# A change to a kernel

A Trainium2 kernel in raw Bass. Each change is traced through the code before it is run; then its result is given, and at the end why.

## The inputs

From the reference program:

~~~python
D_MODEL = 1024
BATCH = 1
SEQ = 256
DEPTH = 1
SB_HEADS = 8
SB_HEAD_DIM = 64
MLA_HEADS = 8
QK_NOPE_DIM = 64
QK_ROPE_DIM = 32
V_HEAD_DIM = 64
Q_LORA_RANK = 256
KV_LORA_RANK = 128
SB_WIDTH = SB_HEADS * SB_HEAD_DIM
MLA_WIDTH = MLA_HEADS * V_HEAD_DIM
D_MIX = SB_WIDTH + MLA_WIDTH
IN_COLS = 3 * SB_WIDTH + Q_LORA_RANK + KV_LORA_RANK + QK_ROPE_DIM
D_FF = 2816
CONV_WIDTH = 3
PLE_DIM = 256
Q_BLOCK = 128
ROPE_THETA = 10000.0
NORM_EPS = 1e-6
MAX_POS_OFFSET = 4096
CHUNK = 64
D_MIX_2 = D_MODEL
C_CONV = D_MIX_2 // 4
CONV_WIDTH_2 = 31
N_HEADS = 8
HEAD_DIM = 64
D_ATT = N_HEADS * HEAD_DIM
D_Q_LAT = 256
D_KV_LAT = 128
IDX_HEADS = 8
IDX_DIM = 64
TOPK_MAX = 256
C_POOL = D_MIX_2 // 4
POOL_WINDOWS = (2, 4, 8, 16)
POOL_GROUP = C_POOL // 4
N_GROUPS = 4
EXPERTS_PER_GROUP = 8
N_EXPERTS = N_GROUPS * EXPERTS_PER_GROUP
D_EXPERT = 512
MOE_BLOCK = 128
EPS = 1e-6
IN_SPLITS = (C_CONV, C_CONV, D_Q_LAT, D_KV_LAT, IDX_HEADS * IDX_DIM, IDX_DIM, IDX_HEADS, C_POOL)
def setup_inputs(seed=0):
    out = dict(first_inputs(seed))
    for name, value in second_inputs(seed + 1).items():
        if name != "x":
            out[name + "_2"] = value
    return out
def setup_inputs(seed=0):
    import zlib
    import numpy as np
    out = dict(_drawn_inputs(seed))
    spreads = {}
    factors = {'conv_b': 6.183,
     'g_ple_gate': 5.526,
     'b_ple_gate': 8.0,
     'norm1_g_2': 8.0,
     'conv_b_2': 52.749,
     'conv_ln_g_2': 8.0,
     'conv_ln_b_2': 50.986,
     'q_norm_g_2': 8.0,
     'kv_norm_g_2': 8.0,
     'w_uq_2': 3.159,
     'w_uk_2': 3.061,
     'pool_scale_2': 5.623,
     'norm2_g_2': 5.33,
     'router_g_b_2': 8.0,
     'router_e_b_2': 8.0}
    for name, (base, spread) in spreads.items():
        noise = np.random.default_rng([zlib.crc32(name.encode()), seed]).standard_normal(out[name].shape)
        drawn = base * np.exp(spread * noise) if base else spread * noise
        out[name] = __import__('jax').numpy.asarray(drawn.astype(out[name].dtype))
    for name, factor in factors.items():
        out[name] = (out[name] * factor).astype(out[name].dtype)
    return out
~~~

## The kernel

This version passes the check below. Parts that the changes do not touch are left out, as marked.

~~~python
import math
import concourse.bass as bass
from concourse import mybir
from contextlib import ExitStack
import numpy as np
F32 = mybir.dt.float32
F32R = mybir.dt.float32r
I32 = mybir.dt.int32
ALU = mybir.AluOpType
ACT = mybir.ActivationFunctionType
AX = mybir.AxisListType
S = 256
# ... lines 13 to 16 left out
BIG = 1e30
GONE = -3.4e38
# ... lines 19 to 37 left out
class Queue:
    def __init__(self, sem, serial=False):
        self.sem, self.count, self.items, self.serial = sem, 0, [], serial
    def __call__(self, fn, *waits, inc=1):
        if self.serial and self.count:
            waits += ((self.sem, self.count),)
        waits = tuple(list(w) if isinstance(w, list) else w for w in waits)
        self.items.append((waits, fn, self.sem if inc else None, 1))
        self.count += 1 if inc else 0
        return (self.sem, self.count)
    def dma(self, fn, sem, value, *waits):
        self.items.append((waits, fn, sem, 16))
        return (sem, value)
    def emit(self, eng):
        seen = {}
        def wait(w):
# ... lines 54 to 59 left out
            sem, v = w
            if v > seen.get(id(sem), 0):
                eng.wait_ge(sem, v)
                seen[id(sem)] = v
        for waits, fn, sem, by in self.items:
# ... lines 65 to 67 left out
            if sem is not None:
                ins.then_inc(sem, by)
def build(nc, A, out):
    with ExitStack() as ctx:
        def sb(name, shape, dt=F32):
            return ctx.enter_context(nc.sbuf_tensor(name, shape, dt))
        def sem(name):
            return ctx.enter_context(nc.semaphore(name))
        ring = sb("ring", [128, RING * SLOT])
        xT = sb("xT", [128, 2048])
# ... lines 78 to 80 left out
        sq = sb("sq", [128, 2048])
        yT = sb("yT", [128, 2048])
        with nc.sbuf_tensor("fr", [128, 17408], F32R) as fr:
            pass
        ar = sb("ar", [128, 17408])
        cols = sb("cols", [128, NCOLS])
        con = sb("con", [128, NCON])
        flag = sb("flag", [128, 1], I32)
        rb = sb("rb", [128, 2, S])
        sd = sb("sd", [128, 2, S])
        misc = sb("misc", [128, 304])
        ps = ctx.enter_context(nc.psum_tensor("ps", [128, 8, 512], F32))
        pe, act, dve = (Queue(sem(f"s_{n}")) for n in ("pe", "act", "dve"))
        pool = Queue(sem("s_pool"), serial=True)
        sp = Queue(None)
        s_ring = [sem(f"s_ring{i}") for i in range(RING)]
        s_out = sem("s_out")
        def load(name, dst, src, *waits):
            return sp.dma(lambda e: e.dma_start(dst, src), sem(f"s_{name}"), 16, *waits)
# ... lines 100 to 105 left out
        def tile(buf, k, o=0):
            return buf[:, o + k * S:o + (k + 1) * S]
        def bank(b, lo=0, hi=512):
            return ps[:, b, lo:hi]
# ... lines 110 to 112 left out
        class Slot:
            def __init__(self, src, n, extra=None):
                if extra is not None:
                    name, places, waits = extra
                    self.i, self.parts, s_, lo = None, [], sem(f"s_{name}"), 0
# ... lines 118 to 130 left out
            def ap(self, lo, n):
                if self.i is None:
                    for a, b, m in self.parts:
                        if a <= lo and lo + n <= b:
                            return m[:, lo - a:lo - a + n]
                return self.mem[:, lo:lo + n]
            def free(self, token):
                if self.i is not None:
                    freed[self.i] = token
        def stream(name, j, n=SLOT, extra=None):
            return Slot(A[name][j][:, 0:n], n, extra)
        read = [None] * 8
# ... lines 143 to 147 left out
        def mm(o, l, r, start, stop, *waits, inc=0):
            return pe(lambda e: e.matmul(o, l, r, start=start, stop=stop, skip_group_check=True), *waits, inc=inc)
        def chain(o, pairs, *waits, first=True):
            n = len(pairs)
            for k, p in enumerate(pairs):
                t = mm(o, p[0], p[1], first and k == 0, k == n - 1, list(waits) if k == 0 else None,
                       p[2] if len(p) > 2 else None, inc=int(k == n - 1))
            return t
        def a_copy(o, i, *w, scale=1.0):
            return act(lambda e: e.activation(o, i, ACT.Copy, scale=scale), *w)
        def a_fn(o, i, f, *w, **kw):
            return act(lambda e: e.activation(o, i, f, **kw), *w)
        def v_copy(o, i, *w):
            return dve(lambda e: e.tensor_copy(o, i), *w)
        def v_tt(o, a, b, op, *w):
            return dve(lambda e: e.tensor_tensor(o, a, b, op), *w)
        def v_ts(o, a, s1, s2, op0, op1, *w):
            if op1 is None:
                return dve(lambda e: e.tensor_scalar(o, a, s1, None, op0), *w)
            return dve(lambda e: e.tensor_scalar(o, a, s1, s2, op0, op1), *w)
        def v_stt(o, a, s, b, op0, op1, *w):
            return dve(lambda e: e.scalar_tensor_tensor(out=o, in0=a, scalar=s, in1=b, op0=op0, op1=op1), *w)
# ... lines 170 to 183 left out
        ident, ntri, ones = cn("ident"), cn("ntri"), cn("ones")
        eps = misc[:, 0:1]
        t_eps = dve(lambda e: e.memset(misc[:, 0:1], EPS))
        def norm_scale(src, nt, dim, which, *waits, at=0, b=None):
            t = a_fn(sq[:, at:at + nt * S], src, ACT.Square, *waits)
# ... lines 189 to 206 left out
        def token_sums(b, squares, which):
            t = group_sums(b, squares, which)
            for j in range(2):
                t2 = mm(ps[:, b, S + j:S + j + 1], sd[:, which, 128 * j:128 * j + 128], ones[:, 0:1], True, True, t, inc=j)
            return t2
        def apply_norm(dst, src, gain, nt, r, t_r, *waits, at=0):
            out_t = []
            for k in range(nt):
                out_t.append(v_stt(tile(dst, k, at), tile(src, k), gain(k), r, ALU.mult, ALU.mult, t_r, d_cols, *waits))
# ... lines 216 to 254 left out
        for name, add, dst in (("sin", 0.0, sinT), ("cos", 0.25, cosT)):
# ... lines 256 to 301 left out
        read[1] = t_rc = v_ts(rcol, ps[:, 1, 0:2], 1.0 / 128, None, ALU.mult, None, t)
# ... lines 303 to 361 left out
        mod = misc[:, 256:304]
        t_mod, part_of = [], {}
# ... lines 364 to 388 left out
        chain(bank(bq, 0, S), tiles_of(w, 0, ncol=448), w.ready, read[bq])
        t1 = chain(bank(bq, S, 512), tiles_of(w, 128, ncol=448))
        chain(bank(bk, 0, S), tiles_of(w, 256, ncol=448), read[bk])
        t2 = chain(ps[R2, bkr, 0:S], tiles_of(w, 384, ncol=448, width=64), read[bkr])
        w.free(t2)
        lat = yT
        read[bq] = t1 = v_tt(by(lat[:, 0:512], S), by(bank(bq), S), wide(rx0, 2), ALU.mult, t1, t_rx)
        read[bk] = tk = v_tt(lat[:, 512:768], bank(bk, 0, S), rx0, ALU.mult, t2)
# ... lines 397 to 400 left out
        read[bkr] = tb
# ... lines 402 to 470 left out
        read[OB[1]] = a_copy(oT[:, 512:1024], bank(OB[1]), pv_done[3])
        t_osb.append(a_fn(ar[:, 512:1024], oT[:, 512:1024], ACT.Square, read[OB[1]]))
        def softmax_heads(score_pair, mask_pair, scale, v, t_vv, bufs, small, fill=None):
# ... lines 474 to 476 left out
            def part1(i):
# ... lines 478 to 483 left out
                t1 = dve(lambda e: e.tensor_reduce(m[:, 0:2], s2[:, :, 0:128], AX.X, ALU.max), t, ptok.get(i - 2))
                t2 = dve(lambda e: e.tensor_reduce(m[:, 2:4], s2[:, :, 128:384], AX.X, ALU.max), t)
# ... lines 486 to 558 left out
        def row_scale(b, nt, at, dim, c, *waits):
            for j in range(2):
                for k in range(nt):
                    o = at + k * S + 128 * j
                    t = mm(ps[:, b, j:j + 1], sq[:, o:o + 128], ones[:, 0:1], j == 0 and k == 0, k == nt - 1, *waits,
                           inc=int(j == 1 and k == nt - 1))
            return row_root(b, dim, c, t)
        def row_root(b, dim, c, t, at=0):
            m = misc[:, c:c + 4]
            read[b] = t = a_fn(m[:, 0:2], ps[:, b, at:at + 2], ACT.Sqrt, t, t_eps, bias=eps, scale=1.0 / dim)
            return m[:, 2:4], dve(lambda e: e.reciprocal(m[:, 2:4], m[:, 0:2]), t)
        def over_rows(b, r, *waits):
            for j in range(2):
                t = mm(bank(b, 128 * j, 128 * j + 128), r[:, j:j + 1].broadcast_to([128, 128]), ident, True, True, *waits, inc=j)
            return t
        part, fac, mt, dg = misc[:, 56:60], misc[:, 72:78], yT, rb[:, 0, :]
        def token_square(j, n, src, *waits):
            i = 2 * j + n
            return a_fn(sq[:, 512 * i:512 * i + 512], src, ACT.Square, *waits, accum_out=part[:, i:i + 1])
        def token_diagonal(j, *waits, beside=None):
            t = v_tt(fac[:, j:j + 1], part[:, 2 * j:2 * j + 1], part[:, 2 * j + 1:2 * j + 2], ALU.add, *waits)
# ... lines 580 to 584 left out
        def leave(j, n, b, t, t_sq, t_mt, t_dg, *waits):
            i = 2 * j + n
            t_sq[j, n] = token_square(j, n, bank(b), t)
            def copy():
                read[b] = t_mt[j, n] = v_copy(mt[:, 512 * i:512 * i + 512], bank(b), t_sq[j, n], *waits)
# ... lines 590 to 627 left out
        XH, XL, FH, FL, WP = 0, 2048, 4096, 9728, 15360
        def split(src, hi, lo, low, *waits):
            t = a_copy(hi, src, *waits)
# ... lines 631 to 640 left out
        t_sq, t_mt, t_dg = {}, {}, {}
# ... lines 642 to 648 left out
        TB = (6, 7, 0, 1)
        tt = [to_features(j, TB, t_dg[j], t_mt[j, 0], t_mt[j, 1]) for j in range(2)]
        t_x = add_turned(TB, lambda k: col("g_post_mix", k), tt)
        sqd = [x_square(i, t_x) for i in range(4)]
# ... lines 653 to 664 left out
        read[3] = th
# ... lines 666 to 668 left out
        def activate(j, bs, t):
            bufs = []
            for half in range(2):
                b, o, yu = bs[half], 1024 * (j % 2) + 512 * half, []
                for i in range(2):
                    f = 2 * j + i + 22 * half
                    y, u = yT[:, o + S * i:o + S * i + S], ps[:, b, S * i:S * i + S]
                    t1 = a_fn(y, u, ACT.Identity, t, conv_prev[j % 2], d_cols, scale=col("conv_w", 88 + f),
                              bias=col("conv_b", f))
                    yu.append((f, y, u, t1))
                t2 = [t1, t1]
# ... lines 680 to 689 left out
            t1 = a_fn(g, g, ACT.Gelu_apprx_tanh, tg_)
            yield
            t1 = p_tt(g, g, v, ALU.mult, t1, tv_)
            yield
            t1 = split(g, fr[:, FH + 512 * j:FH + 512 * j + 512], fr[:, FL + 512 * j:FL + 512 * j + 512], p_tt, t1)
# ... lines 695 to 720 left out
        d_p = sp.dma(lambda e: e.dma_start(ar[:, pT:pT + 512], A["pT"]), sem("s_p"), 16, t_up)
        d_b = sp.dma(lambda e: e.dma_start(ar[:, brow:brow + 1024], A["brow"]), sem("s_b"), 16, t_up)
# ... lines 723 to 730 left out
        t_sq, t_mt, t_dg = {}, {}, {}
# ... lines 732 to 761 left out
        TB = (0, 1, 2, 3)
        tt = [to_features(j, TB, t_dg[j], t_mt[j, 0], t_mt[j, 1]) for j in range(2)]
# ... lines 764 to 768 left out
        sqd = [x_square(i, t_x) for i in range(4)]
        mod_slot(8)
        ZB = {(0, 0): 6, (1, 0): 7, (0, 1): 0, (1, 1): 1}
        t_gz, t_sq, t_dg = {}, {}, {}
# ... lines 773 to 803 left out
        TB = (2, 3, 6, 7)
        tt = [to_features(j, TB, t_dg[j], t_mt[j, 0], t_mt[j, 1]) for j in range(2)]
        t_x = add_turned(TB, lambda k: col("g_post_ple", k), tt)
        sqd = [x_square(i, t_x) for i in range(4)]
# ... lines 808 to 811 left out
        def modulated(part_scale, part_shift, gain):
            gc = misc[:, 64:72]
# ... lines 814 to 826 left out
        ut = ar[:, utri:utri + 128]
        t_ut = p_tt(ut, ones, ntri, ALU.add, t_x)
# ... lines 829 to 839 left out
        read[1] = tg = a_fn(gate, bank(1), ACT.Sigmoid, t, t_x)
        upad = ar[:, up:up + 572].rearrange("p (c t) -> p c t", t=286)
        read[0] = t_u = v_tt(upad[:, :, 30:286], by(bank(0), S), by(gate, S), ALU.mult, tg, t, t_z)
        acc = [ar[:, cacc + S * c:cacc + S * c + S] for c in range(2)]
        t_c = [v_ts(acc[0], upad[:, 0, 0:S], col("conv_k2", 0), col("conv_b2", 0), ALU.mult, ALU.add, t_u, d_cols)]
        for k in range(1, 31):
            t_c[0] = v_stt(acc[0], upad[:, 0, k:k + S], col("conv_k2", k), acc[0], ALU.mult, ALU.add, t_c[0])
        t_c.append(a_fn(acc[1], upad[:, 1, 0:S], ACT.Identity, t_u, d_cols, scale=col("conv_k2", 31), bias=col("conv_b2", 1)))
        t_cp = {}
        def taps(lo, hi):
            for k in range(lo, hi):
                o = ar[:, wT + S * (k % 6):wT + S * (k % 6) + S]
                t = a_fn(o, upad[:, 1, k:k + S], ACT.Copy, t_cp.get(k - 6), scale=col("conv_k2", 31 + k))
# ... lines 853 to 856 left out
        for j in range(2):
            b = 2 + j
            chain(bank(b, 0, S), tiles_of(w, 256 * j), w.ready, read[b])
            t = chain(bank(b, S, 512), tiles_of(w, 256 * j + 128))
            read[b] = a_copy(ar[:, qi + 512 * j:qi + 512 * j + 512], bank(b), t)
            t_qi.append(read[b])
            taps(11 + 8 * j, 19 + 6 * j)
        w.free(t)
        w = stream("win2", 2)
        t = chain(ps[0:72, 4, 0:S], tiles_of(w, 0, width=72), w.ready, read[4])
        ki, wit = ar[:, kiT:kiT + S], ar[64:72, wiT:wiT + S]
        a_copy(ki[0:64, :], ps[0:64, 4, 0:S], t)
        t_wt = a_copy(wit, ps[64:72, 4, 0:S], t, scale=512 ** -0.5)
        read[4] = t_ki = a_copy(ki[64:128, :], ps[0:64, 4, 0:S], t)
        wi = misc[:, 80:96]
        for j in range(2):
            t = mm(ps[:, 5, 8 * j:8 * j + 8], wit[:, 128 * j:128 * j + 128], ident[64:72, 64:72], True, True, t_wt, read[5], inc=j)
        read[5] = t_wi = a_copy(wi, ps[:, 5, 0:16], t)
        t_sc = None
        t_relu = {}
        for i in range(4):
# ... lines 878 to 883 left out
            t = a_fn(as2(rl), two(b), ACT.Relu, t, t_relu.get(i - 2))
            read[b] = read[b + 1] = t
            taps(25 + i, 26 + i)
            for par in range(2):
                h = 2 * i + par
                tn = []
                for lo, hi, c in ((0, 128, 0), (128, 384, 1)):
# ... lines 891 to 893 left out
                    if h == 0:
                        tn.append(v_ts(o, x, s_, 0.0, ALU.mult, ALU.add, t, t_wi))
                    else:
                        tn.append(v_stt(o, x, s_, o, ALU.mult, ALU.add, t, t_sc))
                t_sc = tn
            t_relu[i] = t_sc
# ... lines 900 to 902 left out
        t = dve(lambda e: e.memset(far, OUTSIDE), t_sc)
        wk = ar[:, work:work + 384]
        t = v_copy(wk, sc, t)
        tw = [t, t]
        m8 = misc[:, 96:112]
        def top_rounds(n):
            for _ in range(n):
                for c, (lo, hi) in enumerate(((0, 128), (128, 384))):
                    x, m = wk[:, lo:hi], m8[:, 8 * c:8 * c + 8]
                    tw[c] = dve(lambda e, x=x, m=m: e.max(m, x), tw[c])
                for c, (lo, hi) in enumerate(((0, 128), (128, 384))):
                    x, m = wk[:, lo:hi], m8[:, 8 * c:8 * c + 8]
                    tw[c] = dve(lambda e, x=x, m=m: e.match_replace(x, m, x, GONE), tw[c])
        top_rounds(4)
        for j in range(2):
            t1 = chain(bank(4, S * j, S * j + S), tiles_of(w, 128 + 128 * j), read[4])
        t2 = chain(bank(6, 0, S), tiles_of(w, 384), read[6])
        w.free(t2)
        read[4] = t1 = a_copy(yT[:, 0:512], bank(4), t1)
        tq = a_fn(sq[:, 0:512], yT[:, 0:512], ACT.Square, t1)
        read[6] = tk = a_copy(yT[:, 512:768], bank(6, 0, S), t2)
        tk2 = a_fn(sq[:, 512:768], yT[:, 512:768], ACT.Square, tk)
        w_u = stream("win2", 3, 2048)
        for j in range(2):
            t = chain(bank(7, S * j, S * j + S), tiles_of(w_u, 128 * j, ncol=256), w_u.ready, read[7])
            if j == 0:
                rq, t_rq = row_scale(5, 2, 0, 256, 116, tq, read[5])
                rk_, t_rk = row_scale(0, 1, 512, 128, 120, tk2, read[0])
        w_u.free(t)
        top_rounds(3)
        puv = ar[:, pu:pu + 544].rearrange("p (c t) -> p c t", t=272)
        read[7] = t_pu = a_copy(puv[:, :, 16:272], by(bank(7), S), t, t_z3)
        t = over_rows(5, rq, t_rq, read[5])
        t_cq = []
        for k in range(2):
            t_cq.append(v_stt(tile(ar, k, cqn), tile(yT, k), col("q_norm", k), bank(5, 0, S), ALU.mult, ALU.mult, t, t1))
        read[5] = t_cq[-1]
        t = over_rows(0, rk_, t_rk, read[0])
        read[0] = t_ckv = v_stt(ar[:, ckvn:ckvn + S], yT[:, 512:768], col("kv_norm"), bank(0, 0, S), ALU.mult, ALU.mult, t, tk)
        top_rounds(1)
        ma = ar[:, madd:madd + 384]
        t_ma = v_ts(ma, wk, -3.3e38, -BIG, ALU.is_ge, ALU.mult, tw)
        t_mu = chain(bank(1, 0, S), [(ones, tile(ar, k, cacc)) for k in range(2)], t_c, read[1])
        mu = rb[:, 0, :]
        read[1] = t = a_copy(mu, bank(1, 0, S), t_mu, scale=1.0 / 256)
        cvec = ar[:, cacc:cacc + 512]
        t_d = p_tt(by(cvec, S), by(cvec, S), wide(mu, 2), ALU.subtract, t)
        t_dq = a_fn(sq[:, 768:1280], cvec, ACT.Square, t_d)
# ... lines 951 to 953 left out
        for j in range(2):
            b = 4 if j == 0 else 6
            for n in range(2):
                t = chain(bank(b, n * S, n * S + S),
                          [(w.ap(UQ + k * 512 + 256 * j + 128 * n, 128), tile(ar, k, cqn), t_cq[k]) for k in range(2)], w.ready, read[b])
            read[b] = a_copy(ar[:, qu + 512 * j:qu + 512 * j + 512], bank(b), t)
            t_qu.append(read[b])
        rc, t_rc = row_scale(1, 2, 768, 256, 124, t_dq, read[1])
        for i in range(4):
            b = (7, 5, 4, 6)[i]
            for par in range(2):
                h = 2 * i + par
                t = chain(bank(b, par * S, par * S + S), [(w.ap(UK + 128 * h, 128), tile(ar, i, qu), t_qu[i // 2])], read[b])
            read[b] = a_copy(ar[:, qabs + 512 * i:qabs + 512 * i + 512], bank(b), t)
            t_qa.append(read[b])
        t_vd = []
        for j in range(2):
            b = (7, 5)[j]
            t = chain(bank(b), [(ar[:, ckvn + 128 * j:ckvn + 128 * j + 128], w.ap(UV, 512), t_ckv)], read[b])
            read[b] = a_copy(ar[:, vd + 512 * j:vd + 512 * j + 512], bank(b), t)
            t_vd.append(read[b])
        rw, pw = ar[:, rwo:rwo + 288], ar[:, pwo:pwo + 256]
        pool(lambda e, w=w: e.tensor_copy(rw, w.mem[:, RW:RW + 288]), w.ready)
        t_rw = pool(lambda e, w=w: e.tensor_copy(pw, w.mem[:, RW + 288:RW + 544]), w.ready)
        w.free([t, t_rw])
        t = over_rows(1, rc, t_rc, read[1])
        read[1] = t_dn = v_tt(by(cvec, S), by(cvec, S), wide(bank(1, 0, S), 2), ALU.mult, t, t_d)
        t_mix = []
        for c in range(2):
            t_mix.append(a_fn(tile(yT, c), acc[c], ACT.Silu, t_dn, t_cq, scale=col("ln_g", c), bias=col("ln_b", c)))
        def pview(o, c):
            return ar[:, o:o + 272 * c].rearrange("p (c t) -> p c t", t=272)
        t2 = p_tt(pview(p2, 2)[:, :, 16:272], puv[:, :, 16:272], puv[:, :, 15:271], ALU.add, t_pu)
        t4 = p_tt(pview(p4, 2)[:, :, 16:272], pview(p2, 2)[:, :, 16:272], pview(p2, 2)[:, :, 14:270], ALU.add, t2)
# ... lines 988 to 997 left out
        pmv = by(ar[:, pmx:pmx + 512], S)
        t_pm = p_tt(pmv, pmv, puv[:, :, 16:272], ALU.subtract, tpm)
        gc = misc[:, 48:56]
        t_gc = v_stt(gc, mod[:, 32:40], 1.0, col("norm2_g", 0, 8), ALU.add, ALU.mult, t_mod)
        sh = mod[:, 24:32]
        rwg = ar[:, ctmp:ctmp + 288]
        rw3 = rw.rearrange("p (k n) -> p k n", n=36)
        t_rwg = p_tt(rwg.rearrange("p (k n) -> p k n", n=36), rw3,
                     gc.rearrange("p (k o) -> p k o", o=1).broadcast_to([128, 8, 36]), ALU.mult, t_rw, t_gc, t_u)
        rbias = ar[:, rbo:rbo + 36]
        def dsa_scores(i, b):
            for par in range(2):
                q = qabs + S * (2 * i + par)
                mm(ps[:, b + par, 0:128], ar[:, q:q + 128], ar[:, ckvn:ckvn + 128], True, True,
                   t_qa[i], t_ckv, read[b], read[b + 1])
                t = mm(ps[:, b + par, 128:384], ar[:, q + 128:q + 256], ar[:, ckvn:ckvn + 256], True, True, inc=1)
            return t
        def dsa_mask(i, b, s, t, t_free):
            m2 = ma.rearrange("p (o n) -> p o n", o=1).broadcast_to([128, 2, 384])
            t = v_tt(as2(s), two(b), m2, ALU.add, t, t_free, t_ma)
            read[b] = read[b + 1] = t
            return t
        w_2 = [stream("wout2", j) for j in range(2)]
        mixed, started = [None] * 8, set()
        def wout2(i, ks, last=False):
            b = 4 + i
            for n in range(2):
                for k in ks:
                    t = mm(bank(b, n * S, n * S + S), w_2[i // 2].ap(k * 512 + 256 * (i % 2) + 128 * n, 128), tile(yT, k),
                           b not in started, last and k == ks[-1], w_2[i // 2].ready, mixed[k], read[b],
                           inc=int(n == 1 and k == ks[-1]))
                    started.add(b)
            return t
        def dsa_fill(i):
            if i == 0:
                for k in range(8):
                    t = mm(ps[:, 4, 0:36], sh[:, k:k + 1].broadcast_to([128, 128]), rw3[:, k, :], k == 0, k == 7,
                           t_mod, t_rw, read[4], inc=int(k == 7))
                read[4] = v_tt(rbias, ps[:, 4, 0:36], col("router_b", 0, 36), ALU.add, t, d_cols)
                t_rb.append(read[4])
            elif i == 1:
                for c in range(2):
                    t = chain(bank(5, S * c, S * c + S), [(pw[:, 128 * c:128 * c + 128], tile(ar, c, pmx), t_pm)], t_rw, read[5])
                t_arena.append(t)
                for c in range(2):
                    mixed[c] = t_mix[c]
                    mixed[6 + c] = a_fn(tile(yT, 6 + c), bank(5, S * c, S * c + S), ACT.Copy, t, t_dn, scale=col("pool_scale", c))
                read[5] = mixed[7]
            elif i in (2, 3):
                wout2(0, (0, 1) if i == 2 else (6, 7))
            elif i in (4, 5):
                wout2(1, (0, 1) if i == 4 else (6, 7))
        t_rb, t_arena = [], []
        OB = (6, 7)
        t_at = []
        for j, t in enumerate(softmax_heads(dsa_scores, dsa_mask, 0.125, vd, t_vd,
                              [[pair(o, i) for i in range(2)] for o in (sA, wT)], small, dsa_fill)):
            read[OB[j]] = a_copy(yT[:, 512 + 512 * j:1024 + 512 * j], bank(OB[j]), t, t_ckv)
            mixed[2 + 2 * j] = mixed[3 + 2 * j] = read[OB[j]]
# ... lines 1057 to 1097 stand in the diff
            nonlocal go
            o = ar[:, go:go + 2 * n].rearrange("p (j n) -> p j n", n=n)
            go += 2 * n
            return o
        def rmax(x, *t):
            m = alloc(1)
            return m, dve(lambda e: e.tensor_reduce(m[:, :, 0], x, AX.X, ALU.max), *t)
        def bc(m, n):
            return m.broadcast_to([128, 2, n])
        def first_max(p, n, t):
            m, t = rmax(p, t)
            k = alloc(n)
            t1 = v_tt(k, p, bc(m, n), ALU.is_equal, t)
            rv = cn("rev")[:, 0:n].rearrange("p (o n) -> p o n", o=1).broadcast_to([128, 2, n])
            t1 = v_tt(k, k, rv, ALU.mult, t1)
            m2, t1 = rmax(k, t1)
            return m, k, v_tt(k, k, bc(m2, n), ALU.is_equal, t1), t
        t = [v_stt(lg[:, j, :], ps[:, LG, 36 * j:36 * j + 36], r_h[:, j:j + 1], rbias, ALU.mult, ALU.add, t_lg, t_rh, t_rb, t_arena)
             for j in range(2)]
        read[LG] = t
        gm, goh, t, t_gm = first_max(lg[:, :, 0:4], 4, t)
        dg = alloc(4)
        t_dg = v_tt(dg, lg[:, :, 0:4], bc(gm, 4), ALU.subtract, t_gm)
        t_dg = a_fn(dg, dg, ACT.Exp, t_dg)
        def four(ap):
            return ap.rearrange("p j (g e) -> p j g e", e=8)
# ... lines 1124 to 1151 stand in the diff
            o = base + 256 * (g % 2)
            return ar[:, o:o + 256].rearrange("p (j n) -> p j n", j=2)
        def choose(g):
            t_S[g] = []
            for j in range(2):
                o = choice(S_, g)[:, j, :].rearrange("p (e c) -> p e c", c=32)
                kb = key[:, j, 4 * g:4 * g + 4].rearrange("p (e o) -> p e o", o=1).broadcast_to([128, 4, 32])
# ... lines 1159 to 1183 stand in the diff
                o, x = (choice(base, g)[:, j, :].rearrange("p (e c) -> p e c", c=32) for base in (SG, S_))
# ... lines 1185 to 1191 stand in the diff
        more = {7 + i: (f"more{i}", places, t_arena) for i, places in enumerate(free_at)}
        av, aT, ysb, st = 1536, 2048, 2560, 3584
        sl = aT
        W1, W2_ = bank(0), bank(1)
        t_xg, t_used = {}, {}
        t_sl = t_av = t_aT = t_y = t_st = None
        p_aT = p_w2 = p_cmb = None
        G2ROW, FROW = 5888, 6912
        t_rows = []
        def over_tokens():
            for j in range(2):
                for k in range(8):
                    mm(ps[:, YB[2 * j + k // 4], 128 * (k % 4):128 * (k % 4) + 128], xT[:, k * S + 128 * j:k * S + 128 * j + 128],
                       ident, False, False, tt[k])
        def spread_row(o, c):
            for n in range(2):
                b = 2 + n
                for k in range(4 * n, 4 * n + 4):
                    t = mm(bank(b, 128 * (k % 4), 128 * (k % 4) + 128), c[:, k:k + 1].broadcast_to([128, 128]), ident, True, True,
                           t_mod, read[b], inc=int(k % 4 == 3))
                read[b] = a_copy(ar[:, o + 512 * n:o + 512 * n + 512], bank(b), t)
                t_rows.append(read[b])
        def gather(g, n):
            b = 2 + n
            for c in range(4):
# ... lines 1217 to 1223 stand in the diff
                x = ps[:, b, 128 * c:128 * c + 128]
                if n:
                    t1 = a_fn(o, x, ACT.Identity, t, t_used.get(g - 2), t_gc, scale=gc[:, k:k + 1], bias=sh[:, k:k + 1])
                else:
# ... lines 1228 to 1235 stand in the diff
        for g in range(NE // 4):
            x0 = 1024 * (g % 2)
            if g + 1 < NE // 4:
                choose(g + 1)
                weigh(g + 1)
            for hbk in range(2):
# ... lines 1242 to 1252 stand in the diff
                    t_sl = a_fn(ar[:, sl:sl + 512], W1, ACT.Silu, t, t_av, p_w2)
                    read[0] = t_sl
            t_used[g] = t
            read[1] = t_av = v_tt(ar[:, av:av + 512], ar[:, sl:sl + 512], W2_, ALU.mult, t, t_sl, p_aT)
            if g == 0:
                spread_row(G2ROW, mod[:, 40:48])
            elif g + 1 < NE // 4:
                gather(g + 1, 0)
            for k in range(4):
                t = pe(lambda e, k=k: e.transpose(ps[:, 0, 128 * k:128 * k + 128], ar[:, av + 128 * k:av + 128 * k + 128], ident),
                       t_av, read[0], inc=int(k == 3))
            p_aT = t
            read[0] = t_aT = a_copy(ar[:, aT:aT + 512], bank(0), t, p_w2)
            for j in range(2):
                t = pe(lambda e, j=j, g=g: e.transpose(ps[:, 1, 128 * j:128 * j + 128], choice(SG, g)[:, j, :], ident),
                       t_SG[g], read[1], inc=j)
            t_turned[g] = t
            read[1] = t_st = v_copy(ar[:, st:st + S], bank(1, 0, S), t, p_cmb)
            for k in range(4):
                w = expert_slot(12 * g + 8 + k)
                for n in range(2):
                    for q in range(4):
                        t = mm(ps[32 * q:32 * q + 32, 2 + n, :], ar[:, aT + 128 * k + 32 * q:aT + 128 * k + 32 * q + 32],
                               w.ap(1024 * q + 512 * n, 512), k == 0, k == 3, w.ready, t_aT, read[2 + n],
                               inc=int(n == 1 and q == 3))
                w.free(t)
            p_w2 = t
            ty = []
            for n in range(2):
                o = 512 * n
                read[2 + n] = v_tt(ar[:, ysb + o:ysb + o + 512], bank(2 + n), ar[:, G2ROW + o:G2ROW + o + 512], ALU.mult, t, t_rows, p_cmb)
                ty.append(read[2 + n])
            t_sum = {}
            for n in range(2):
                for j in range(2):
                    t_sum[j, n] = mm(bank(YB[2 * j + n]), ar[:, st + 128 * j:st + 128 * j + 128],
                                     ar[:, ysb + 512 * n:ysb + 512 * n + 512], g == 0, g == NE // 4 - 1, ty[n], t_st,
                                     read[YB[2 * j + n]] if g == 0 else None, inc=1)
            p_cmb = t_sum[1, 1]
            if g == 0:
                gather(1, 0)
            if g + 1 < NE // 4:
                gather(g + 1, 1)
            if g == 1:
                over_tokens()
            if g == 2:
                spread_row(FROW, col("final_g", 0, 8))
        main = (pe, act, dve, pool, sp)
        others = [Queue(sem(f"o_{n}")) for n in ("pe", "act", "dve")]
        o_ring = [sem(f"o_ring{i}") for i in range(RING)]
        def overflow(pe, act, dve, sp):
            uses, freed, turn = [0] * RING, [None] * RING, [0]
            def slot(j):
                i = turn[0] % RING
                turn[0] += 1
                uses[i] += 1
                dst = ring[:, i * SLOT:(i + 1) * SLOT]
                return i, sp.dma(lambda e: e.dma_start(dst, A["exps"][j]), o_ring[i], 16 * uses[i], freed[i])
            def omm(o, l, r, start, stop, *waits, inc=0):
# ... lines 1312 to 1315 left out
            for i, b in enumerate(YB):
                t_kept = act(lambda e, i=i, b=b: e.activation(ar[:, kept + 512 * i:kept + 512 * i + 512], bank(b), ACT.Copy))
            t = dve(lambda e: e.scalar_tensor_tensor(out=G, in0=key, scalar=32.0, in1=G, op0=ALU.is_ge, op1=ALU.mult))
            for j in range(2):
                t2 = pe(lambda e, j=j: e.transpose(ps[0:32, 0, 128 * j:128 * j + 128], G[:, j, :], ident), t, inc=j)
            gTt = ar[0:32, gT:gT + S]
            t_gT = act(lambda e: e.activation(gTt, ps[0:32, 0, 0:S], ACT.Copy), t2)
            rd[0] = t_gT
            for n in range(4):
                for c in range(4):
                    y = yT[:, 512 * n + 128 * c:512 * n + 128 * c + 128]
                    t = pe(lambda e, n=n, c=c, y=y: e.transpose(ps[:, n, 128 * c:128 * c + 128], y, ident),
                           rd[0] if n == 0 else None, inc=int(c == 3))
                for c in range(4):
                    k = 4 * (n % 2) + c
                    o, x = hT[:, k * S + 128 * (n // 2):k * S + 128 * (n // 2) + 128], ps[:, n, 128 * c:128 * c + 128]
                    t_gT = rd[n] = act(lambda e, o=o, x=x, k=k: e.activation(o, x, ACT.Identity, scale=gc[:, k:k + 1],
                                                                          bias=sh[:, k:k + 1]), t)
            t_gr, t_gb, t_a2, t_sl = [None] * 2, [None] * 2, [None] * 2, [None] * 2
            for ex in range(NE):
# ... lines 1336 to 1340 left out
                t_gr[p] = t = omm(bank(3, 0, S), ones[0:32, :], gr, True, True, t, rd[3], inc=1)
                rd[3] = t_gbc = act(lambda e, gb=gb: e.activation(gb, bank(3, 0, S), ACT.Copy), t, t_gb[p])
                acts = []
                hs = []
                for hbk in range(2):
                    for s_ in range(4):
                        i, rdy = slot(12 * (ex // 4) + 4 * hbk + s_)
                        for m in range(4):
                            for kk_ in range(2):
                                k = 2 * s_ + kk_
                                o = i * SLOT + 1024 * q + 512 * kk_ + 128 * m
                                t = omm(ps[:, m // 2, (m % 2) * S:(m % 2) * S + S] if hbk == 0 else
                                        ps[:, 2 if m < 2 else 3, (m % 2) * S:(m % 2) * S + S],
                                        ring[:, o:o + 128], tile(hT, k), k == 0 and m % 2 == 0, k == 7,
                                        rdy, rd[m // 2 + 2 * hbk], t_gbc, inc=int(m == 3 and kk_ == 1))
                        freed[i] = t
                    hs.append(t)
                for m in range(4):
# ... lines 1359 to 1361 left out
                    t1 = act(lambda e, s2=s2, m=m, c=c: e.activation(s2, ps[:, m // 2, c:c + S], ACT.Silu), hs, t_sl[0])
                    rd[m // 2] = t1
                    t1 = dve(lambda e, s2=s2, a_=a_, m=m, c=c: e.tensor_tensor(a_, s2, ps[:, 2 + m // 2, c:c + S], ALU.mult), t1, t_a2[p])
                    rd[2 + m // 2] = t1
                    acts.append(dve(lambda e, a_=a_, gb=gb: e.tensor_tensor(a_, a_, gb, ALU.mult), t1))
# ... lines 1367 to 1377 left out
            for m in range(8):
                o, y, g2 = tile(xT, m), ps[:, YB[m // 2], (m % 2) * S:(m % 2) * S + S], mod[:, 40 + m:41 + m]
                t = dve(lambda e, o=o, y=y, g2=g2: e.tensor_scalar(o, y, g2, None, ALU.mult), t)
            for j in range(2):
                for n in range(2):
                    b = YB[2 * j + n]
                    omm(bank(b), ident, ar[:, kept + 1024 * j + 512 * n:kept + 1024 * j + 512 * n + 512], True, False, t, t_kept)
                    for c in range(4):
                        o = (4 * n + c) * S + 128 * j
                        t2 = omm(bank(b, 128 * c, 128 * c + 128), xT[:, o:o + 128], ident, False, True, inc=int(c == 3))
            return t2
        ends = [(q.sem, q.count) for q in (pe, act, dve, pool)]
# ... lines 1390 to 1392 left out
        def branch(mine, over):
            def run(e):
                e.wait_ge(*t_flag)
                reg = e.alloc_register()
                e.reg_load(reg, flag[0:1, 0:1])
                with e.If_ne(reg, 0):
                    for s_, n in ends:
                        e.wait_ge(s_, n)
                    over.emit(e)
                    e.wait_ge(*t_end)
            mine.items.append(((), run, None, 0))
        for mine, over in ((pe, o_pe), (act, o_act), (dve, o_dve), (sp, o_sp)):
            branch(mine, over)
        part, whole = misc[:, 116:120], misc[:, 120:126]
        act(lambda e: e.preload_act_table_set("sqrt_and_others"), inc=0)
        t_sq = {}
        for n in range(2):
            for j in range(2):
                i = 2 * j + n
                t_sq[j, n] = a_fn(hT[:, 512 * i:512 * i + 512], bank(YB[i]), ACT.Square, t_sum[j, n], accum_out=part[:, i:i + 1])
        for j in range(2):
            t = v_tt(whole[:, j:j + 1], part[:, 2 * j:2 * j + 1], part[:, 2 * j + 1:2 * j + 2], ALU.add, t_sq[j, 0], t_sq[j, 1])
            t = a_fn(whole[:, 2 + j:3 + j], whole[:, j:j + 1], ACT.Sqrt, t, t_eps, bias=eps, scale=1.0 / 1024)
            r = whole[:, 4 + j:5 + j]
            t = dve(lambda e, j=j, r=r: e.reciprocal(r, whole[:, 2 + j:3 + j]), t)
            for n in range(2):
                o = 1024 * j + 512 * n
                t = v_stt(yT[:, o:o + 512], bank(YB[2 * j + n]), r, ar[:, FROW + 512 * n:FROW + 512 * n + 512], ALU.mult, ALU.mult,
                          t, t_rows)
            sp.dma(lambda e, j=j: e.dma_start(out[:, 1024 * j:1024 * j + 1024], yT[:, 1024 * j:1024 * j + 1024]), s_out, 16, t)
# ... lines 1423 to 1446 left out
def _slots(parts):
    out = np.zeros((len(parts), 128, SLOT), np.float32)
    for i, w in enumerate(parts):
# ... lines 1450 to 1452 left out
def lay_out(I):
# ... lines 1454 to 1458 left out
    A["xT"] = _feat(L["x"][0])
    A["pT"] = _feat(L["p"][0, 0])
    A["brow"] = np.ascontiguousarray(np.broadcast_to(L["b_ple_gate"].reshape(1, 1024), (128, 1024)))
    A["pos"] = np.ascontiguousarray(np.broadcast_to(L["positions"].astype(np.int32).reshape(1, S), (128, S)))
# ... lines 1463 to 1549 left out
~~~

## The check

Each version is built for the chip and then run in the instruction-level simulator with its race detector on. The run must end, and the outputs must be finite and agree with the reference within bounds. A version can fail by a data race, a semaphore race, a deadlock, NaN or inf, wrong values, a read of memory that it has not written, or a refusal by the build. The simulator fills memory that was never written with NaN and refuses most reads of bytes that still belong to an earlier tile. The race detector takes semaphore waits and drains, with what follows from them, as order. Queue order serves between TensorE's matmuls and transposes, except in the row-tile case below; on another engine it does not order a compute instruction's write after an earlier compute instruction's read, whatever the distance. It also counts as data races, when nothing orders them, two engines on one PSUM bank and 32-partition quadrant, reads included; two matmuls from different row tiles of one tiling mode into one bank and quadrant; and two Pool instructions in which different Q7 cores both read or both write the same 16 partitions, the cores being counted from each operand's start partition. A wait on an engine's compute instruction covers its earlier compute instructions. Most reads of SBUF or PSUM bytes last written under another tensor's name are refused, padding included.

## Change 1, to the kernel above

~~~diff
--- before.py
+++ after.py
@@ -1057,41 +1057,56 @@
             t_at.append(read[OB[j]])
         t_arena += [t, t_at, t_c, t_pm, t_pu, t_d, t_rwg, t_rb]
         LG, ST = 0, 1
-        tt, t_lg, sqd = [], None, []
-        def tile_sums(i):
-            for n in range(2):
-                k = 2 * i + n
-                for j in range(2):
-                    o = k * S + 128 * j
-                    mm(ps[:, LG, 36 * j:36 * j + 36], xT[:, o:o + 128], rwg[:, 36 * k:36 * k + 36], k == 0 and j == 0, k == 7,
-                       tt[k], t_rwg, read[LG])
-                for j in range(2):
-                    o = k * S + 128 * j
-                    t = mm(ps[:, ST, j:j + 1], sq[:, o:o + 128], ones[:, 0:1], k == 0 and j == 0, k == 7, sqd[i], read[ST],
-                           inc=int(n == 1 and j == 1))
+        tt, t_lg, t_sq = [], None, {}
+        act(lambda e: e.preload_act_table_set("sqrt_and_others"), inc=0)
+        def tile_logits(k):
+            for j in range(2):
+                o = k * S + 128 * j
+                t = mm(ps[:, LG, 36 * j:36 * j + 36], xT[:, o:o + 128], rwg[:, 36 * k:36 * k + 36], k == 0 and j == 0, k == 7,
+                       tt[k], t_rwg, read[LG], inc=j)
             return t
-        for i in range(4):
-            t = wout2(i, (2, 3, 4, 5) if i < 2 else (0, 1, 6, 7, 2, 3, 4, 5), last=True)
-            w_2[i // 2].free(t)
+        def tile_squares(k):
+            q = 32 * (k % 4)
+            return mm(ps[q:q + 32, ST, 0:S], ones[:, 0:32], tile(sq, k), k < 4, k >= 4, t_sq[k], read[ST], inc=1)
+        def wout2_tile(k, ks):
+            i, n = k // 2, k % 2
             b = 4 + i
-            for n in range(2):
-                k = 2 * i + n
-                tt.append(v_stt(tile(xT, k), bank(b, n * S, n * S + S), mod[:, 16 + k:17 + k], tile(xT, k), ALU.mult, ALU.add, t, t_mod))
+            for kk_ in ks:
+                t = mm(bank(b, n * S, n * S + S), w_2[i // 2].ap(kk_ * 512 + 256 * (i % 2) + 128 * n, 128), tile(yT, kk_),
+                       b not in started, kk_ == ks[-1], w_2[i // 2].ready, mixed[kk_], read[b], inc=int(kk_ == ks[-1]))
+                started.add(b)
+            x = tile(xT, k)
+            tt.append(v_stt(x, bank(b, n * S, n * S + S), mod[:, 16 + k:17 + k], x, ALU.mult, ALU.add, t, t_mod))
             read[b] = tt[-1]
-            sqd.append(a_fn(sq[:, i * 512:(i + 1) * 512], xT[:, i * 512:(i + 1) * 512], ACT.Square, tt[-1], t_rc))
-            if i:
-                t_lg = tile_sums(i - 1)
-        t_lg = tile_sums(3)
-        r_h, t_rh = row_root(ST, 1024, 112, t_lg)
-        t_h2 = []
-        for n, b in enumerate((2, 3, 4, 5)):
+            t_sq[k] = a_fn(tile(sq, k), x, ACT.Square, tt[-1], t_rc)
+            return t
+        for k in range(8):
+            t = wout2_tile(k, (2, 3, 4, 5) if k < 4 else (0, 1, 6, 7, 2, 3, 4, 5))
+            if k == 3 or k == 7:
+                w_2[k // 4].free(t)
+            for p in {3: (0, 1), 5: (2, 3), 6: (4, 5), 7: (6, 7)}.get(k, ()):
+                t_lg = tile_logits(p)
+                t_st = tile_squares(p)
+        sums = ar[:, 768:1024]
+        t_st = a_copy(sums, bank(ST, 0, S), t_st, t_arena)
+        def token_major(n):
+            b = 2 + n
             for c in range(4):
                 k = 4 * (n % 2) + c
                 x = xT[:, k * S + 128 * (n // 2):k * S + 128 * (n // 2) + 128]
                 t = pe(lambda e, b=b, c=c, x=x: e.transpose(ps[:, b, 128 * c:128 * c + 128], x, ident), read[b], tt[k],
                        inc=int(c == 3))
-            read[b] = a_fn(yT[:, 512 * n:512 * n + 512], bank(b), ACT.Copy, t, t_rh, t_lg, scale=r_h[:, n // 2:n // 2 + 1])
-            t_h2.append(read[b])
+            return t
+        t_tr = {0: token_major(0)}
+        for j in range(2):
+            t = mm(ps[:, ST, S + j:S + j + 1], sums[:, 128 * j:128 * j + 128], ones[:, 0:1], True, True, t_st, inc=j)
+        r_h, t_rh = row_root(ST, 32 * 1024, 112, t, S)
+        t_h2 = {}
+        for n in (0, 2, 1, 3):
+            if n:
+                t_tr[n] = token_major(n)
+            read[2 + n] = t_h2[n] = a_fn(yT[:, 512 * n:512 * n + 512], bank(2 + n), ACT.Copy, t_tr[n], t_rh, t_lg,
+                                         scale=r_h[:, n // 2:n // 2 + 1])
         go = 80
         lg = ar[:, 0:72].rearrange("p (j n) -> p j n", n=36)
         def alloc(n):
@@ -1124,28 +1139,23 @@
         def over(ap):
             return ap.rearrange("p j (o e) -> p j o e", o=1).broadcast_to([128, 2, 4, 8])
         gex = goh.rearrange("p j (g o) -> p j g o", o=1).broadcast_to([128, 2, 4, 8])
-        pick, el = alloc(32), alloc(8)
-        t = v_tt(four(pick), four(lg[:, :, 4:36]), gex, ALU.mult, t)
-        t = dve(lambda e: e.tensor_reduce(el, pick.rearrange("p j (g e) -> p j e g", e=8), AX.X, ALU.add), t)
-        m1, oh1, t, t_m1 = first_max(el, 8, t)
-        rest = alloc(8)
-        t = v_stt(rest, oh1, -BIG, el, ALU.mult, ALU.add, t)
-        m2, oh2, t, t_m2 = first_max(rest, 8, t)
-        msk = alloc(8)
-        t_oh2 = t
-        t = v_tt(msk, oh1, oh2, ALU.add, t)
-        M = alloc(32)
-        tM = v_tt(four(M), gex, over(msk), ALU.mult, t)
-        key = alloc(32)
+        away, masked, top, few, left, M, key = alloc(4), alloc(32), alloc(8), alloc(8), alloc(32), alloc(32), alloc(32)
+        t_few = dve(lambda e: e.memset(few, 3.0e38), t_arena)
+        t = v_ts(away, goh, BIG, BIG, ALU.mult, ALU.subtract, t)
+        t_mk = v_tt(four(masked), four(lg[:, :, 4:36]), away.rearrange("p j (g o) -> p j g o", o=1).broadcast_to([128, 2, 4, 8]),
+                    ALU.add, t)
+        t = [dve(lambda e, j=j: e.max(top[:, j, :], masked[:, j, :]), t_mk) for j in range(2)]
+        t_top = v_copy(few[:, :, 0:2], top[:, :, 0:2], t, t_few)
+        t = [dve(lambda e, j=j: e.match_replace(left[:, j, :], few[:, j, :], masked[:, j, :], GONE), t_top) for j in range(2)]
+        tM = v_ts(M, left, -3.3e38, None, ALU.is_le, None, t)
         t_k1 = v_ts(key, M, -1000.0, 1000.0, ALU.mult, ALU.add, tM)
         rk = 1
-        m0, m1_ = M[:, 0, :], M[:, 1, :]
-        chain(ps[:, rk, 0:32], [(ut, m0)], tM, t_ut, read[rk])
-        t_rk0 = chain(ps[:, rk, 32:64], [(ones, m0), (ut, m1_)])
-        t_rk = chain(ps[:, rk, 64:96], [(ones, m0), (ones, m1_)])
+        m0, m1_, both = M[:, 0, :], M[:, 1, :], M.rearrange("p j n -> p (j n)")
+        mm(ps[:, rk, 0:64], ut, both, True, False, tM, t_ut, read[rk])
+        t_rk0 = mm(ps[:, rk, 32:64], ones, m0, False, True, inc=1)
         S_, SG = 512, 1024
         key2 = key.rearrange("p j n -> p (j n)")
-        t_key = v_tt(key2, key2, ps[:, rk, 0:64], ALU.add, t_k1, t_rk)
+        t_key = v_tt(key2, key2, ps[:, rk, 0:64], ALU.add, t_k1, t_rk0)
         iota = cn("iota").rearrange("p (o c) -> p o c", o=1)
         t_S, t_SG, t_taken, t_turned = {}, {}, {}, {}
         def choice(base, g):
@@ -1159,25 +1169,10 @@
                 t_S[g].append(v_tt(o, kb, iota.broadcast_to([128, 4, 32]), ALU.is_equal, t_key, t_taken.get(g - 2),
                                    t_SG.get(g - 2)))
         choose(0)
-        gs = alloc(1)
-        t1 = dve(lambda e: e.tensor_reduce(gs[:, :, 0], dg, AX.X, ALU.add), t_dg)
-        de = alloc(1)
-        t2 = v_tt(de, m2, m1, ALU.subtract, t_m1, t_m2)
-        t2 = a_fn(de, de, ACT.Exp, t2)
-        den = alloc(1)
-        t1 = v_stt(den, de, 1.0, gs, ALU.add, ALU.mult, t1, t2)
-        t1 = dve(lambda e: e.reciprocal(den, den), t1)
-        v_tt(oh2, oh2, bc(de, 8), ALU.mult, t2, t_oh2, t)
-        gat = alloc(8)
-        t2 = v_tt(gat, oh1, oh2, ALU.add, (dve.sem, dve.count))
-        t2 = v_tt(gat, gat, bc(den, 8), ALU.mult, t1, t2)
-        G = alloc(32)
-        tG = v_tt(four(G), gex, over(gat), ALU.mult, t2)
+        share, gs, denom, G = alloc(32), alloc(1), alloc(1), left
         assert go <= 512
-        mxc = alloc(1)
-        t = dve(lambda e: e.tensor_reduce(mxc[:, 0, :], ps[:, rk, 64:96], AX.X, ALU.max), t_rk)
-        read[rk] = t
-        t_flag = v_ts(flag[:, :], mxc[:, 0, :], 32.0, None, ALU.is_gt, None, t)
+        t1 = v_tt(share, masked, bc(top[:, :, 0:1], 32), ALU.subtract, t_top)
+        t_sh = a_fn(share, share, ACT.Exp, t1)
         def weigh(g):
             t_SG[g] = []
             for j in range(2):
@@ -1185,7 +1180,6 @@
                 gb = G[:, j, 4 * g:4 * g + 4].rearrange("p (e o) -> p e o", o=1).broadcast_to([128, 4, 32])
                 t_SG[g].append(pool(lambda e, o=o, x=x, gb=gb: e.tensor_tensor(o, x, gb, ALU.mult), tG, t_S[g],
                                     t_turned.get(g - 2)))
-        weigh(0)
         YB = (4, 5, 6, 7)
         free_at = [[ar[:, 3840 + SLOT * i:3840 + SLOT * (i + 1)]] for i in range(3)]
         free_at.append([hT[:, :], ar[:, 16128:17152], rb.rearrange("p a t -> p (a t)"), sd.rearrange("p a t -> p (a t)")])
@@ -1217,7 +1211,7 @@
                 k = 4 * n + c
                 t = chain(ps[:, b, 128 * c:128 * c + 128],
                           [(yT[:, 1024 * j + 128 * k:1024 * j + 128 * k + 128], choice(S_, g)[:, j, :]) for j in range(2)],
-                          t_S[g], t_h2, read[b])
+                          t_S[g], list(t_h2.values()), read[b])
             for c in range(4):
                 k = 4 * n + c
                 o = sq[:, 1024 * (g % 2) + 128 * k:1024 * (g % 2) + 128 * k + 128]
@@ -1228,8 +1222,36 @@
                     t1 = v_ts(o, x, gc[:, k:k + 1], sh[:, k:k + 1], ALU.mult, ALU.add, t, t_used.get(g - 2), t_gc)
             read[b] = t1
             t_xg[g, n], t_taken[g] = t1, t
-        gather(0, 0)
-        gather(0, 1)
+        def first_gather(p):
+            tk = []
+            for k in (2 * p, 2 * p + 1):
+                b, c = 2 + 2 * (p % 3) + k % 2, 0
+                for j in range(2):
+                    t = mm(bank(b, c, c + 128), yT[:, 1024 * j + 128 * k:1024 * j + 128 * k + 128], choice(S_, 0)[:, j, :],
+                           j == 0, j == 1, t_S[0][j], t_h2[2 * j + k // 4], read[b], inc=j)
+                o = sq[:, 128 * k:128 * k + 128]
+                if k % 2:
+                    t1 = a_fn(o, bank(b, c, c + 128), ACT.Identity, t, t_gc, scale=gc[:, k:k + 1], bias=sh[:, k:k + 1])
+                else:
+                    t1 = v_ts(o, bank(b, c, c + 128), gc[:, k:k + 1], sh[:, k:k + 1], ALU.mult, ALU.add, t, t_gc)
+                read[b] = t1
+                tk.append(t1)
+            t_taken[0] = t
+            return tk
+        t_first = {0: first_gather(0)}
+        mm(ps[:, rk, 64:96], ones, m0, False, False)
+        t_rk = mm(ps[:, rk, 64:96], ones, m1_, False, True, inc=1)
+        mxc = misc[:, 80:81]
+        t = dve(lambda e: e.tensor_reduce(mxc, ps[:, rk, 64:96], AX.X, ALU.max), t_rk, t_sc)
+        read[rk] = t
+        t_flag = v_ts(flag[:, :], mxc, 32.0, None, ALU.is_gt, None, t)
+        t1 = dve(lambda e: e.tensor_reduce(gs[:, :, 0], dg, AX.X, ALU.add), t_dg)
+        t = v_tt(share, share, M, ALU.mult, t_sh, tM)
+        t2 = dve(lambda e: e.tensor_reduce(denom[:, :, 0], share, AX.X, ALU.add), t)
+        t2 = v_tt(denom, denom, gs, ALU.mult, t1, t2)
+        t2 = dve(lambda e: e.reciprocal(denom, denom), t2)
+        tG = v_tt(G, share, bc(denom, 32), ALU.mult, t, t2)
+        weigh(0)
         placed = {j: stream("exps", j, extra=more.get(j)) for j in (0, 1, 2, 3, 4, 7, 8, 9, 10, 5, 6)}
         def expert_slot(j):
             return placed[j] if j in placed else stream("exps", j)
@@ -1242,11 +1264,14 @@
                 for s_ in range(4):
                     j = 12 * g + 4 * hbk + s_
                     w = expert_slot(j)
+                    for p in {1: (1, 2), 2: (3,)}.get(j, ()):
+                        t_first[p] = first_gather(p)
                     for kk_ in range(2):
                         k = 2 * s_ + kk_
                         for q in range(4):
                             t = mm(ps[32 * q:32 * q + 32, hbk, :], sq[:, x0 + 128 * k + 32 * q:x0 + 128 * k + 32 * q + 32],
-                                   w.ap(1024 * q + 512 * kk_, 512), k == 0, k == 7, w.ready, t_xg[g, k // 4], read[hbk],
+                                   w.ap(1024 * q + 512 * kk_, 512), k == 0, k == 7, w.ready,
+                                   t_xg[g, k // 4] if g else t_first[k // 2], read[hbk],
                                    inc=int(kk_ == 1 and q == 3))
                     w.free(t)
                 if hbk == 0:
~~~

### Trace

1. The diff, hunk by hunk.
- Hunk 1: `wout2_tile(k)` replaces the per-bank loop: the wout2 matmuls, the `v_stt` into `xT` and the Square into `sq` now go per 256-column half of banks 4 to 7. `tile_logits` writes bank 0. `tile_squares` writes bank 1 in column tiles of 32 partitions. New are `sums = ar[:, 768:1024]`, `token_major` in order 0, 2, 1, 3 on banks 2 to 5, and `row_root` with `dim` 32·1024 at column 256.
- Hunk 2: the top two come from `max` and `match_replace`; new allocations in `ar`; rank matmuls in bank 1 with other start flags.
- Hunk 3: the gate arithmetic becomes `share`, `gs`, `denom`, with `G = left`; the flag block is removed.
- Hunk 4: `weigh(0)` is removed here.
- Hunk 5: `gather` waits on `list(t_h2.values())`.
- Hunk 6: `first_gather(p)` on banks 2 to 7; count matmuls in `ps[:, 1, 64:96]`; `mxc = misc[:, 80:81]`; the gate tail; `weigh(0)`.
- Hunk 7: `first_gather(1..3)` is called inside the expert loop; group 0 waits on `t_first`.

2. Hunk 1, bank and waits of `wout2_tile`. `i, n = k // 2, k % 2` and `b = 4 + i`.
- k=0: bank 4, columns 0:256, ks (2,3,4,5). k=1: bank 4, columns 256:512.
- k=4: bank 6, columns 0:256. k=5: bank 6, columns 256:512. k=7: bank 7, columns 256:512.
- Question: can the matmuls of k=1 write bank 4 while VectorE reads the half of k=0? The two halves span all 128 partitions, so they share bank and quadrants.
- The line `read[b] = tt[-1]` now stands inside `wout2_tile`, after the `v_stt`. Each matmul of k=1 has `read[b]` among its waits, evaluated at call time, so it waits for `tt[0]`. The `v_stt` of k=1 waits on `t`, the last matmul of k=1, which carries `inc=1`. The same holds for k=3, 5, 7. The `read[b]` wait closes it.

3. Start flags in banks 4 to 7. `started` holds 4 and 5 from `dsa_fill`, so k=0..3 add to the partial sums of both halves. At k=4, `6 not in started` gives start on the first matmul only. The Trainium skill, "PSUM — Partial Sum Buffer", states that such a matmul clears the written-bits of the whole bank on its quadrants and that a matmul without it overwrites where the bit is clear. So k=5 overwrites with its first matmul and then adds; the VectorE read between them changes no bit. Bank 7 runs the same way. `w_2[0]` serves k=0..3 and is freed at k=3; `w_2[1]` at k=7.

4. `tile_squares` and `sums`.
- p=0..3 write partitions 0, 32, 64, 96 onward with start; p=4..7 add to the same quadrants. The zero region is per quadrant, so the four groups are independent. All use K=128 rows: column tiles, not row tiles.
- Each partition holds the sum of two tiles. The matmul `sums[:, 128j:128j+128]` against `ones[:, 0:1]` adds 128 partitions: 32 times the total, matching `32 * 1024`.
- `a_copy(sums, bank(ST, 0, S), t_st, t_arena)` waits for the last `tile_squares`; the two small matmuls into bank 1 wait on that copy; `row_root` waits on `t` and sets `read[1]`.
- `sums` lies in `choice(S_, 1)` (512+256 to 1024). `choose(1)` waits on `t_key`, which waits on `t_rk0`, a later TensorE instruction than the readers of `sums`.

5. `token_major`. n=0 writes bank 2, n=2 bank 4, n=1 bank 3, n=3 bank 5, each waiting on `read[b]` and `tt[k]`; `read[4] = tt[1]`, `read[5] = tt[3]`. The copies into `yT` wait on `t_lg`, which follows every wout2 matmul that reads `yT`. Bank 0 is read by the `lg` steps after `t_lg`.

6. Hunk 2 and 3, space and values.
- `go`: 80, `first_max` adds 2+8+2 = 92, `dg` 8 = 100, then 8+64+16+16+64+64+64 = 396, then 64+2+2 = 464, before whatever lines 1124 onward add. The unchanged part there is small and not printed; 464 is under 512.
- `away` is 0 for the chosen group and −1e30 elsewhere. `few` holds the top two and six values 3.0e38 that match nothing. `left` gets GONE at two places, and `is_le -3.3e38` marks them.
- `share` is exp(masked − top0): 0 outside the group; times `M` and divided by `denom·gs` it equals the old gate.
- `G = left`: its write `tG` follows the read by `tM` through `t`, which waits on `tM`.
- Rank: the first matmul starts and writes 0:64; the second adds `ones·m0` into 32:64. The count matmuls on 64:96 find clear bits, overwrite, then add. The values hold.

7. Hunk 6, bank 1 across engines.
- The reader: `t_key = v_tt(key2, key2, ps[:, rk, 0:64], ...)` on VectorE, waiting on `t_rk0`.
- The writers: `mm(ps[:, rk, 64:96], ones, m0, False, False)` and the next one carry no wait of their own. In the old code they preceded the read, since `t_key` waited on `t_rk`. Question: are they ordered after `t_key`?
- Before them on TensorE stand the matmuls of `first_gather(0)`, which wait on `t_S[0][j]`. `choose(0)` waits on `t_key`. TensorE takes its waits in queue order, so the count matmuls follow `t_key`. That chain closes the suspicion.
- The reduce waits on `t_rk` and sets `read[rk]`; the hbk=1 matmuls wait on `read[1]`.
- `mxc` overwrites `wi`; it waits on `t_sc`, the last readers.

8. `first_gather` banks, `b = 2 + 2*(p % 3) + k % 2`.
- p=0: k=0 bank 2, k=1 bank 3. p=1: banks 4, 5. p=2: banks 6, 7. p=3: banks 2, 3 again, waiting on `read[b]` from p=0.
- Even k is read by VectorE, odd k by ScalarE, always on different banks.
- `t_h2[2*j + k//4]` names the copy that wrote `yT[:, 1024j+128k]`: k=5, j=1 gives offset 1664, block 3.
- The writes to `sq[:, 128k]` follow its TensorE readers through `t`, and the Squares through `t_sq` waits on those readers.
- Timing of keys: j=0 uses `t_first[0]`; j=1 makes p=1, 2; j=2 makes p=3; s_=3 uses `t_first[3]`. All exist.
- The interleaved matmuls touch banks 2 to 7 and leave the open group in bank 0 alone. The `t_sum` matmuls at g=0 start and wait on `read[YB]`, now the gather's readers.
- `t_taken[0]` ends as the last matmul of p=3, which `choose(2)` needs. `t_xg[0, ·]` is no longer read.

9. Deadlock. `first_gather(1..3)` queues VectorE work behind `choose(1)`, which waits on `t_key` only, and behind the gate tail, which waits on `t_rk` and `t_sh`; both come earlier on their queues. `weigh(0)` and `weigh(1)` wait on `tG`. No cycle forms. The `overflow` block uses `G` and `key`, both still defined at shape [128, 2, 32]. `t_few` waits on `t_arena`; `share` and `away` follow it through the `lg` steps.

10. Weighing. No fault was found that is certain. The riskiest new access is the pair of wait-free count matmuls into bank 1 beside the read by `t_key`; the wait on `t_S[0][j]` in `first_gather(0)` closes it. Next is the half-bank split in `wout2_tile`, closed by `read[b] = tt[-1]`. What remains is the build's treatment of `match_replace` with a separate output and the unprinted lines. The version is expected to pass.

Verdict before the run: it passes the check (chance of passing: 77 in 100).

### Result

The version passed the check. It also gave the right result on a Trainium2 chip.

## Why change 1 passed

A near version failed with a data race:

~~~text
PsumBankConflict: PSUM bank conflict (core 0): DVE READ(ps) and the earlier PE WRITE(ps) both use PSUM bank 2, partitions 0-31, and nothing orders them: the earlier instruction is PE instruction #2212 and engine DVE is only synchronized with PE instructions through #2208.
Prior Instruction I-3701 :  PE Matmult out=[dt.float32@ps_set+1280:[[4096, 128], [1, 128]]] in=[dt.float32@ar_set+640:[[17408, 128], [1, 128]], dt.float32@yT_set+1536:[[2048, 128], [1, 128]]] start_tensor_calc=False stop_tensor_calc=True tile_size=(128, 128) tile_position=(0, 0)  update:S[s_pe]++1
[cut]
~~~

From that version to this one:

~~~diff
--- before.py
+++ after.py
@@ -1226,5 +1226,5 @@
             tk = []
             for k in (2 * p, 2 * p + 1):
-                b, c = 2 + k % 2, 128 * (k // 2)
+                b, c = 2 + 2 * (p % 3) + k % 2, 0
                 for j in range(2):
                     t = mm(bank(b, c, c + 128), yT[:, 1024 * j + 128 * k:1024 * j + 128 * k + 128], choice(S_, 0)[:, j, :],
@@ -1235,4 +1235,5 @@
                 else:
                     t1 = v_ts(o, bank(b, c, c + 128), gc[:, k:k + 1], sh[:, k:k + 1], ALU.mult, ALU.add, t, t_gc)
+                read[b] = t1
                 tk.append(t1)
             t_taken[0] = t
@@ -1266,6 +1267,4 @@
                     for p in {1: (1, 2), 2: (3,)}.get(j, ()):
                         t_first[p] = first_gather(p)
-                        if p == 3:
-                            read[2], read[3] = t_first[3]
                     for kk_ in range(2):
                         k = 2 * s_ + kk_
~~~

The most fragile place is `first_gather`, whose matmuls run between the expert matmuls while VectorE and ScalarE still read earlier gathers. The rule, from the Trainium skill's "PSUM — Partial Sum Buffer" and the message: two engines on one bank and quadrant need an order, even on different columns.

The near version used `b, c = 2 + k % 2, 128 * (k // 2)` and set `read[2], read[3]` only at p == 3. At j=1, `first_gather(1)` and `first_gather(2)` are queued back to back, both on banks 2 and 3. The message's matmul starts at 1280 = 2·512 + 256 and reads `yT_set+1536` = 1024 + 128·4: k=4, j=1. The reader is cut from the message, but the count names it: the `v_ts` of k=2, whose only TensorE wait is its own matmul, four before (#2208 against #2212), and nothing made the k=4 matmuls wait for it.

Now `2 + 2 * (p % 3) + k % 2` puts p=0, 1, 2 on banks 2/3, 4/5, 6/7, which separates that pair. p=3 returns to banks 2 and 3, and `read[b] = t1` makes it wait for the readers of p=0. The same line serves the g=0 matmuls that wait on `read[YB[2 * j + n]]`. The skill says such a collision gives wrong reads on the chip; the near version on a chip is not run.

The trace in hindsight. The forecast was right. Step 8 decided it: it ran the bank map for p=0..3 and closed the reuse of banks 2 and 3 with `read[b]`. Step 10 ranked the count matmuls as riskiest and left `first_gather`, where the near version failed, out of the ranking. One sentence of step 6 is false: it calls the part from line 1124 onward not printed, but those lines stand in the diff and in the kernel, every `alloc` is shown, and 464 is the exact total of `go`. The pass settles that `assert go <= 512` holds and that the build takes `match_replace` with a separate output; the chip run confirms the values.

To carry over. When a PSUM gather is split into pieces issued back to back, list the bank of each piece, not its columns. Check that pieces in flight together use different banks, or that each reader is recorded in the token on which the next matmul into that bank waits.
